# A change to a kernel

A Trainium2 kernel in raw Bass. Each change is traced through the code before it is run; then its result is given, and at the end why.

## The inputs

From the reference program:

~~~python
D_MODEL = 1024
BATCH = 1
SEQ = 256
DEPTH = 2
CHUNK = 64
NORM_EPS = 1e-6
ROPE_BASE = 10000.0
RET_HEADS = 4
RET_DK = 128
RET_DV = 128
RET_QK_W = RET_HEADS * RET_DK
RET_W = RET_HEADS * RET_DV
RET_GN_EPS = 1e-5
RWKV_HEAD = 64
RWKV_HEADS = 8
RWKV_W = RWKV_HEADS * RWKV_HEAD
RWKV_DECAY_LORA = 64
RWKV_AAA_LORA = 64
RWKV_GATE_LORA = 160
RWKV_GN_EPS = 64e-5
RWKV_SPLITS = (RWKV_W, 2 * RWKV_W, 3 * RWKV_W, 3 * RWKV_W + RWKV_DECAY_LORA, 3 * RWKV_W + RWKV_DECAY_LORA + RWKV_AAA_LORA)
RWKV_COLS = 3 * RWKV_W + RWKV_DECAY_LORA + RWKV_AAA_LORA + RWKV_GATE_LORA
MLA_HEADS = 8
MLA_Q_LORA = 256
MLA_KV_LORA = 128
MLA_NOPE = 64
MLA_ROPE = 32
MLA_V = 64
MLA_W = MLA_HEADS * MLA_V
Q_BLOCK = 128
N_BRANCH = 3
BRANCH_W = 512
IN_SIZES = (RET_QK_W, RET_QK_W, RET_W, RET_W, RWKV_COLS, MLA_Q_LORA, MLA_KV_LORA + MLA_ROPE, N_BRANCH * D_MODEL)
IN_SPLITS = tuple(np.cumsum(IN_SIZES)[:-1].tolist())
IN_COLS = sum(IN_SIZES)
D_FF = 2816
N_EXPERTS = 8
TOP_K = 2
~~~

The reference program's inputs, by name, type and shape:

~~~text
x: float32 [1, 256, 1024]
positions: int32 [1, 256]
attn_norm: float32 [2, 1024]
w_in: float32 [2, 1024, 7360]
rwkv_mu: float32 [2, 1824]
rwkv_w0: float32 [2, 512]
rwkv_w2: float32 [2, 64, 512]
rwkv_a0: float32 [2, 512]
rwkv_a2: float32 [2, 64, 512]
rwkv_g2: float32 [2, 160, 512]
rwkv_k_k: float32 [2, 512]
rwkv_k_a: float32 [2, 512]
rwkv_r_k: float32 [2, 8, 64]
rwkv_lnx_w: float32 [2, 512]
mla_q_norm: float32 [2, 256]
mla_w_qb: float32 [2, 256, 768]
mla_kv_norm: float32 [2, 128]
mla_w_kvb: float32 [2, 128, 1024]
w_branch: float32 [2, 3, 512, 1024]
w_o: float32 [2, 1024, 1024]
ffn_norm: float32 [2, 1024]
ffn_w_gate: float32 [1, 1024, 2816]
ffn_w_up: float32 [1, 1024, 2816]
ffn_w_down: float32 [1, 2816, 1024]
moe_router: float32 [1, 1024, 8]
moe_w_gate: float32 [1, 8, 1024, 3584]
moe_w_up: float32 [1, 8, 1024, 3584]
moe_w_down: float32 [1, 8, 3584, 1024]
final_norm: float32 [1024]
~~~

## The kernel

This version passes the check below. Parts that the changes do not touch are left out, as marked.

~~~python
import numpy as np
import concourse.bass as bass
from concourse import mybir
F32 = mybir.dt.float32
I32 = mybir.dt.int32
ALU = mybir.AluOpType
ACT = mybir.ActivationFunctionType
AX = mybir.AxisListType
P = 128
SEQ, D, DEPTH, CHUNK = 256, 1024, 2, 64
T = SEQ // P
KD = D // P
RH, RW = 4, 512
NH, HD, W = 8, 64, 512
LORA = 288
# ... lines 16 to 19 left out
DECAY = float(np.exp(-0.5))
EPS = 1e-6
RING = 3
BANKS = 8
# ... lines 24 to 31 left out
C_RET, C_RWKV, C_MLA, C_GATE = 0, 2048, 2048 + RWCOLS, 2048 + RWCOLS + MLAC
def constants():
    i = np.arange(P)
    same = (i[:, None] // CHUNK) == (i[None, :] // CHUNK)
    s, t = i[:, None], i[None, :]
    c = {"ident": np.eye(P)}
    c["ones"] = np.ones((P, P))
    c["upto"] = (s <= t)
    c["chunk_upto"] = (s <= t) & same
    c["chunk_sel"] = np.stack([i < CHUNK, i >= CHUNK], 1)
    sc, tc = s % CHUNK, np.arange(CHUNK)[None, :]
    strict, incl = sc < tc, sc <= tc
    c["pair_mask"] = np.concatenate([-1.0 * strict, incl, -1.0 * strict, incl], 1)
    b = DIAG
    lv = []
    while b < CHUNK:
        lv.append((sc // (2 * b) == tc // (2 * b)) & ((sc // b) % 2 == 1) & ((tc // b) % 2 == 0))
        b *= 2
    c["levels"] = np.concatenate([x.astype(np.float64) for x in lv], 1)
    c["same_block"] = (s // DIAG == t // DIAG)
    c["chunk_block"] = (sc // DIAG == tc // DIAG)
    c["in_block"] = (i[:, None] % DIAG == np.arange(DIAG)[None, :])
    c["block_parity"] = np.stack([i // DIAG % 2 == 0, i // DIAG % 2 == 1], 1)
    g = np.arange(SEQ)
    lg = np.log(1.0 - 2.0 ** (-5.0 - np.arange(RH)))
    ret = []
    for h in range(RH):
        m = np.exp(lg[h] * np.abs(g[None, :] - i[:, None])) * 128 ** -0.5
        ret.append(m * (i[:, None] // CHUNK <= g[None, :] // CHUNK))
    c["ret_mask"] = np.concatenate(ret, 1)
    c["mla_mask"] = np.where(i[None, :] // CHUNK <= i[:, None] // CHUNK, 0.0, -1e30)
    c["slots"] = np.tile(np.arange(P, dtype=np.float64), (P, 1))
    f32 = np.float32
    inv = [f32(1.0) / (f32(10000.0) ** (np.arange(0, d, 2, dtype=f32) / f32(d))) for d in (128, ROPE)]
    c["inv_freq"] = np.tile(np.concatenate(inv), (P, 1))
    c["experts"] = np.tile(np.arange(NE, dtype=np.float64), (P, 1))
    c["earlier"] = np.tile((np.arange(NE)[None, :] < np.arange(NE)[:, None]).reshape(1, -1), (P, 1))
    out, at = {}, 0
    for k, v in c.items():
        v = v.astype(np.float32)
        out[k] = (at, v.shape[1])
        at += v.shape[1]
    return out, np.ascontiguousarray(np.concatenate([v.astype(np.float32) for v in c.values()], 1))
CONST_AT, CONST = constants()
LEVELS = int(np.log2(CHUNK // DIAG))
VECTORS = ["mu", "w0", "a0", "k_k", "k_a", "r_k", "lnx"]
VEC_AT = {"mu": (0, RWCOLS)}
# ... lines 79 to 84 stand in the diff
TWO_PI += [_c2, float(np.float32(_left - _c2))]
ROUND = 1.5 * 2 ** 23
BRANCHES = (0, 2, 1)
def panels():
    out = []
    for l in range(DEPTH):
# ... lines 91 to 100 left out
IN_PANELS = [(C_RWKV + 1536, LORA), (C_RWKV, 512), (C_RWKV + 512, 512), (C_RWKV + 1024, 512),
             (0, 512), (512, 512), (1024, 512), (1536, 512), (C_MLA, MLAC)]
FFN_COLS = [512] * 5 + [256]
# ... lines 104 to 163 left out
JOB_AT = {n: i for i, (n, _) in enumerate(JOBS)}
def place_jobs():
    bank_of, before, last = {}, {}, {b: -1 for b in range(BANKS)}
    for k, (name, _) in enumerate(JOBS):
# ... lines 168 to 176 left out
BANK_OF, BEFORE = place_jobs()
ITEM = moe_jobs()
ITEM_AT = {n: i for i, (n, _) in enumerate(ITEM)}
PANELS = panels()
# ... lines 181 to 188 left out
class Own:
# ... lines 190 to 192 left out
    def step(self, ins, sem=None):
        sem = sem or self.step_sem
        self.count[id(sem)] = self.count.get(id(sem), 0) + 1
        ins.then_inc(sem, 1)
        self.last = (sem, self.count[id(sem)])
# ... lines 198 to 203 left out
class Signals:
    def __init__(self, nc):
        new = nc.alloc_semaphore
        self.ident_loaded = new("ident_loaded")
        self.const_loaded = new("const_loaded")
# ... lines 209 to 215 stand in the diff
        self.i_hi_ready = new("i_hi_ready")
        self.i_lo_ready = new("i_lo_ready")
        self.i_half_used = new("i_half_used")
        self.i_x_hi_ready = new("i_x_hi_ready")
        self.i_x_lo_ready = new("i_x_lo_ready")
# ... lines 221 to 283 left out
        self.y_pairs_done = new("y_pairs_done")
        self.route_exp = new("route_exp")
        self.route_diff = new("route_diff")
        self.mask_ready = new("mask_ready")
        self.items_ready = new("items_ready")
# ... lines 289 to 296 stand in the diff
        size = -(-int(np.prod(shape[1:])) * 4 // 32) * 32
        if where is None:
            where = at[0]
            at[0] += size
        return nc.alloc_sbuf_tensor_at(name, shape, dt, offset=where)
    h = sb("h", [P, T, D])
    hnT_at = at[0]
    hnT = sb("hnT", [P, KD, SEQ])
    hn_at = at[0]
    hn = sb("hn", [P, T, D])
    y_ret = sb("y_ret", [P, T, W], where=hn_at)
    y_mla = sb("y_mla", [P, T, W], where=hn_at + 4096)
    ring_at = at[0]
# ... lines 310 to 317 stand in the diff
    pos_f = sb("pos_f", [P, T])
    stat = sb("stat", [P, 8, 16])
    den = sb("den", [P, NH, T])
    smax = sb("smax", [P, NH, T])
    decay_end = sb("decay_end", [P, T, 4, 2])
    router = sb("router", [P, KD, NE])
    E = at[0]
    vec = sb("vec", [P, VEC_COLS])
    pr_at = at[0]
    pr = sb("pr", [P, T, RWCOLS])
    scratch = at[0]
# ... lines 329 to 333 left out
    ec_at = at[0]
# ... lines 335 to 339 left out
    B = at[0]
# ... lines 341 to 343 left out
    ix_hi = sb("ix_hi", [P, KD, SEQ], F32R, where=ec_at - 4096)
    ix_lo = sb("ix_lo", [P, KD, SEQ], F32R, where=ec_at + 4096)
# ... lines 346 to 348 left out
    mkT = [sb(f"mkT{g}", [P, 4, SEQ], where=w) for g, w in enumerate((B + 8192, B + 24576))]
# ... lines 350 to 371 left out
    merged = sb("merged", [P, T, D], where=B)
    sigs = [sb(f"sig{n}", [P, 2, T, 512], where=w) for n, w in enumerate((E, E + 8192, ec_at))]
# ... lines 374 to 377 left out
    gT_hi = sb("gT_hi", [P, KD, SEQ], F32R, where=B + 16384)
    gT_lo = sb("gT_lo", [P, KD, SEQ], F32R, where=B + 8192)
    gT = sb("gT", [P, KD, SEQ], where=hnT_at)
    k_hi = [sb(f"k_hi{n}", [P, QUARTER], F32R, where=w) for n, w in enumerate(
        (B + 24576, B + 28672, B + 32768, B + 36864, B + 40960, scratch + 8192, B + 53248, ec_at - 4096))]
    gx_hi = sb("gx_hi", [P, KD, SEQ], F32R, where=B + 16384)
    gx_lo = sb("gx_lo", [P, KD, SEQ], F32R, where=hnT_at)
    g_hi = [sb(f"g_hi{n}", [P, QUARTER], F32R, where=w) for n, w in enumerate(
# ... lines 386 to 390 left out
    fxT = sb("fxT", [P, KD, SEQ], where=B + 45056)
    f_hi = sb("f_hi", [P, 4, HALF], F32R, where=pr_at)
    fx_hi = sb("fx_hi", [P, KD, SEQ], F32R, where=hnT_at)
    fx_lo = sb("fx_lo", [P, KD, SEQ], F32R, where=ec_at)
# ... lines 395 to 397 left out
    xg_hi = sb("xg_hi", [P, KD, P], F32R, where=X + 49152)
    xg_lo = sb("xg_lo", [P, KD, P], F32R, where=X + 53248)
# ... lines 400 to 406 left out
    ey_hi = sb("ey_hi", [P, D], F32R, where=X + 97280)
    ey_lo = sb("ey_lo", [P, D], F32R, where=X + 108544)
# ... lines 409 to 415 left out
    fin = sb("fin", [P, T, D], where=X)
    fgain = sb("fgain", [P, D], where=X + 104448)
# ... lines 418 to 429 left out
    banks = [nc.alloc_psum_tensor(f"bank{i}", [P, 512], F32) for i in range(BANKS)]
    s = Signals(nc)
    x_loaded = [nc.alloc_semaphore(f"x{t}_loaded") for t in range(T)]
    slot_loaded = [nc.alloc_semaphore(f"slot{i}_loaded") for i in range(RING)]
# ... lines 434 to 438 left out
    NPAN = len(PANELS)
    def product(eng, job):
        eng.wait_ge(s.product_ready, JOB_AT[job] + 1)
        return banks[BANK_OF[job]]
# ... lines 443 to 445 left out
    def used_up(n):
        kind, l, j, _ = PANELS[n]
        if kind == "ffn_down" and j < 5:
            return s.f_half_used, 12 + 2 * (j + 1)
        job = {"in": f"in{j}_1.{l}", "ffn_gate": f"fg{j}1.0", "ffn_up": f"fu{j}1.0", "ffn_down": "fd11.0",
               "lora": f"g1.{l}", "mla": f"mk11.{l}", "gate": f"gt{2 * j + 1}.{l}",
               "branch": f"br{j}11.{l}", "o": f"o{j}1.{l}"}[kind]
        return s.product_ready, JOB_AT[job] + 1
    FIRST_FFN = next(m for m, p in enumerate(PANELS) if p[0] == "ffn_gate")
    def ffn_half(q, ring=ring):
        width = FFN_COLS[q // 4] * 4 if q < 24 else FFN_COLS[(q - 24) // 2] // P * D // 2
        return ring[:, (FIRST_FFN + q // 2) % RING, width * (q % 2):width * (q % 2) + width], width
    NIN = 2 * len(IN_PANELS)
    def in_half(l, q, ring=ring):
        width = IN_PANELS[q // 2][1] * KD // 2
        return ring[:, (PANELS.index(("in", l, q // 2, 1))) % RING, width * (q % 2):width * (q % 2) + width], width
# ... lines 462 to 471 left out
    def g_quarter(l, n, ring=ring):
        return ring[:, PANELS.index(("gate", l, n // 4, 1)) % RING, QUARTER * (n % 4):QUARTER * (n % 4) + QUARTER]
# ... lines 474 to 478 left out
    def g_panel_loaded(eng, l, n):
        if n % 4 == 0:
            m = PANELS.index(("gate", l, n // 4, 1))
            eng.wait_ge(slot_loaded[m % RING], panel_loaded(m))
    def k_quarter(l, n, ring=ring):
        m = PANELS.index((("branch", l, 1, 1), ("o", l, 1, 1))[n // 4])
        return ring[:, m % RING, QUARTER * (n % 4):QUARTER * (n % 4) + QUARTER], m
    def ahead(eng, job):
        eng.wait_ge(s.product_ready, len(JOBS) + AHEAD - (len(ITEM) - 1 - ITEM_AT[job]))
        return banks[ITEM_AT[job] % BANKS]
    def half_used(q, item):
        before, q = (1, q + 2 * EP) if q < 0 else (0, q)
# ... lines 491 to 495 left out
    def panel_loaded(n):
        return 16 * sum(PANELS[m][3] for m in range(n + 1) if m % RING == n % RING)
    def rows(w):
        return w.rearrange("(p c) n -> p c n", p=P)
# ... lines 500 to 503 left out
    @block.sync
    def _(sp):
        sp.dma_start(cst[:, 0:P], const[:, 0:P]).then_inc(s.ident_loaded, 16)
        sp.dma_start(h[:, 0, :], x[0, 0:P, :]).then_inc(x_loaded[0], 16)
# ... lines 508 to 515 stand in the diff
                sp.wait_ge(*used_up(n - RING))
            slot = ring[:, n % RING, :]
            sem = slot_loaded[n % RING]
            def cols(w, c0, width):
# ... lines 520 to 526 stand in the diff
            elif kind == "lora":
                sp.dma_start(slot[0:64, 0:512], rwkv_w2[l]).then_inc(sem, 16)
                sp.dma_start(slot[64:128, 0:512], rwkv_a2[l]).then_inc(sem, 16)
                sp.dma_start(slot[:, 512:1024], rwkv_g2[l, 0:128, :]).then_inc(sem, 16)
                sp.dma_start(slot[0:32, 1024:1536], rwkv_g2[l, 128:160, :]).then_inc(sem, 16)
            elif kind == "mla":
                sp.dma_start(slot[:, 0:1536].rearrange("p (c n) -> p c n", c=2), rows(mla_w_qb[l])).then_inc(sem, 16)
                sp.dma_start(slot[:, 1536:2560], mla_w_kvb[l]).then_inc(sem, 16)
            elif kind == "branch":
                cols(w_branch[l, j], 0, D)
            elif kind == "o":
                cols(w_o[l], 512 * j, 512)
            elif kind == "ffn_gate":
                cols(ffn_w_gate[0], 512 * j, FFN_COLS[j])
            elif kind == "ffn_up":
                cols(ffn_w_up[0], 512 * j, FFN_COLS[j])
            else:
                cols(ffn_w_down[0, 512 * j:512 * j + FFN_COLS[j], :], 0, D)
        def expert_panels(e, item):
            for m in range(EP):
                i = (NPAN + m) % RING
                if m < RING:
                    sp.wait_ge(*used_up(NPAN - RING + m))
                sp.wait_ge(s.lo_ready, item * (2 * EP) + (2 * RING + 2 * (m - RING + 1)))
                if m < 14:
                    w = (moe_w_gate, moe_w_up)[m % 2][0, bass.ds(e, 1), :, 512 * (m // 2):512 * (m // 2) + 512]
                    k, order = KD, "o (c p) n -> p (o c) n"
                else:
                    w = moe_w_down[0, bass.ds(e, 1), 512 * (m - 14):512 * (m - 14) + 512, :]
                    k, order = 4, "o (p c) n -> p (o c) n"
                sp.dma_start(ring[:, i, :].rearrange("p (c n) -> p c n", c=k),
                             w.rearrange(order, p=P)).then_inc(slot_loaded[i], 16)
        with sp.Fori(0, SURE) as item:
            expert_panels(item, item)
        sp.wait_ge(s.items_ready, 1)
        n_items = sp.value_load(items[0:1, 24:25], min_val=SURE, max_val=SURE + 3)
        with sp.If(n_items > SURE):
            with sp.Fori(SURE, n_items) as item:
                e = sp.value_load(items[0:1, bass.ds(item + 12, 1)], min_val=0, max_val=NE - 1)
                expert_panels(e, item)
            sp.nop()
        with sp.Else():
            sp.nop()
        sp.wait_ge(s.lo_ready, n_items * (2 * EP) + (2 * RING + 2 * (1 - RING)))
        sp.dma_start(ring[:, NPAN % RING, :].rearrange("p (c n) -> p c n", c=KD),
                     moe_w_gate[0, 0, :, 0:512].rearrange("(c p) n -> p c n", p=P)).then_inc(slot_loaded[NPAN % RING], 16)
        for t in range(T):
            sp.wait_ge(s.fin_ready, t + 1)
            sp.dma_start(out[0, t * P:(t + 1) * P, :], fin[:, t, :]).then_inc(s.out_stored, 16)
        sp.wait_ge(s.out_stored, 16 * T)
    @block.gpsimd
    def _(pool):
        for t in range(T):
            pool.dma_start(pos_i[:, t:t + 1], positions[:, t * P:(t + 1) * P].rearrange("a p -> p a"))\
                .then_inc(s.pos_loaded, 16)
        pool.dma_start(router[:], moe_router[0].rearrange("(c p) n -> p c n", p=P)).then_inc(s.router_loaded, 16)
# ... lines 583 to 593 left out
        for l in range(DEPTH):
            if l:
                pool.wait_ge(s.merged_done, 2 * T * l)
            for name, w in (("mu", rwkv_mu[l]), ("w0", rwkv_w0[l]), ("a0", rwkv_a0[l]), ("k_k", rwkv_k_k[l]),
                            ("k_a", rwkv_k_a[l]), ("r_k", rwkv_r_k[l].rearrange("h d -> (h d)")),
                            ("lnx", rwkv_lnx_w[l])):
# ... lines 600 to 639 left out
        pool.dma_start(fgain[:], final_norm.partition_broadcast(P)).then_inc(s.fgain_loaded, 16)
    @block.scalar
    def _(act):
# ... lines 643 to 650 left out
            act.wait_ge(s.var_ready, T * m + t + 1)
            own.step(A.activation(factor(m, t), factor(m, t), ACT.Sqrt), s.root_ready)
        def copy_out(job, dst, cols=None, rows_=P, scale=1.0):
            b = product(act, job)
            src = b[0:rows_, 0:cols or 512]
# ... lines 656 to 677 stand in the diff
                elif l and q < 2:
                    act.wait_ge(s.f_half_used, 18 + 4 * q)
                own.step(A.activation(i_hi[:, (q + 1) % 4, 0:width], src, ACT.Copy), s.i_hi_ready)
            if l:
                in_hi(0)
                in_hi(1)
            for t in range(T):
# ... lines 685 to 687 left out
                for u in range(2):
                    four, tok = slice(4 * u, 4 * u + 4), slice(t * P, (t + 1) * P)
# ... lines 690 to 697 left out
            for j, (c0, width) in enumerate(IN_PANELS):
# ... lines 699 to 703 left out
                for t in range(T):
                    if j < 4:
                        o = 1536 if j == 0 else 512 * (j - 1)
                        dst = pr[:, t, o:o + width]
                    elif j < 8:
# ... lines 709 to 711 left out
                    copy_out(f"in{j}_{t}.{l}", dst, width, scale=factor(2 * l, t))
# ... lines 713 to 716 left out
                if j < 4:
# ... lines 718 to 720 left out
                    act.dma_start(prev[16:P, :, o:o + width], pr[15:P - 1, :, o:o + width])\
                        .then_inc(shift_loaded[j], 16)
                    act.dma_start(prev[1:16, :, o:o + width], pr[0:15, :, o:o + width])\
                        .then_inc(shift_loaded[j], 16)
                    act.dma_start(prev[0:1, 1, o:o + width], pr[P - 1:P, 0, o:o + width])\
# ... lines 726 to 746 left out
            copy_out(f"g0.{l}", gg[:, 0, :])
            own.step(A.activation(gx_hi[:], hnT[:], ACT.Copy), s.gx_hi_ready)
            copy_out(f"g1.{l}", gg[:, 1, :])
            for t in range(T):
# ... lines 751 to 757 stand in the diff
                    ins = A.activation(cT[:, i, t * P:(t + 1) * P], b[:, i * P:(i + 1) * P], ACT.Copy,
                                       scale=mgain[:, l, i:i + 1])
                    own.step(ins) if i < 2 else own.free(ins, f"cT{t}.{l}")
            read_out(act, f"z1.{l}")
# ... lines 762 to 821 left out
            def gn_root(m, c0):
                act.wait_ge(s.gn_var_ready, 3 * l + m + 1)
                own.step(A.activation(stat[:, 4, c0:c0 + 8], stat[:, 4, c0:c0 + 8], ACT.Sqrt), s.gn_root_ready)
            def turned_tile(t):
                b, tok = product(act, f"yT1{t}.{l}"), slice(t * P, (t + 1) * P)
# ... lines 827 to 835 left out
            def merged_high(t):
                own.settle()
                for u in range(2):
                    part = slice(4 * u, 4 * u + 4), slice(t * P, (t + 1) * P)
                    own.step(A.activation(gT_hi[:, part[0], part[1]], gT[:, part[0], part[1]], ACT.Copy),
# ... lines 841 to 895 left out
            def ffn_high(q):
                src, width = ffn_half(q)
# ... lines 898 to 902 left out
                own.step(A.activation(f_hi[:, q % 4, 0:width], src, ACT.Copy), s.f_hi_ready)
# ... lines 904 to 952 left out
        def gathered_hi(eng_wait):
            for u in range(2):
                b = eng_wait(f"gx{u}")
                for i in range(4):
                    ins = A.activation(xg_hi[:, 4 * u + i, :], b[:, i * P:(i + 1) * P], ACT.Copy,
                                       scale=gains[:, 1, 1, 4 * u + i:4 * u + i + 1])
# ... lines 959 to 966 left out
        with act.Fori(0, n_items) as item:
            def item_product(job, back=0):
                act.wait_ge(s.product_ready, item * len(ITEM) + (len(JOBS) + AHEAD + ITEM_AT[job] + 1 - back))
                return banks[ITEM_AT[job] % BANKS]
            def hi(q):
                if q % 2 == 0:
                    m = q // 2
                    i = (NPAN + m) % RING
                    before = 16 * sum(PANELS[n][3] for n in range(NPAN) if n % RING == i)
# ... lines 976 to 1002 left out
        def last_product(job):
            act.wait_ge(s.product_ready, n_items * len(ITEM) + (len(JOBS) + AHEAD + ITEM_AT[job] + 1 - len(ITEM)))
            return banks[ITEM_AT[job] % BANKS]
# ... lines 1006 to 1012 left out
    def _(pe):
# ... lines 1014 to 1016 left out
        def bank(job):
            k = BEFORE[job]
            if k >= 0:
                e = JOBS[k][1]
                pe.wait_ge(freed[e], freed_count(k, e))
            return banks[BANK_OF[job]]
        def panel(kind):
            n = used[0]
            assert PANELS[n][0] == kind, (n, PANELS[n], kind)
# ... lines 1026 to 1028 left out
        def panel_of(kind, l, j):
            n = PANELS.index((kind, l, j, 1))
# ... lines 1031 to 1035 left out
        def transpose_rows(job, src, t, u, blocks=False):
            b = bank(job)
            for i in range(4):
                n = 4 * u + i
                cols = slice(n * P, n * P + P) if blocks else slice(n, D, KD)
                ins = TR(b[:, i * P:(i + 1) * P], src[:, t, cols], ident)
# ... lines 1042 to 1047 left out
        def project(job, lhs, slot, k, width, t, c0=0, row=None):
            b = bank(job)
            w = slot[:, 0:k * (row or width)].rearrange("p (c n) -> p c n", c=k)
            for c in range(k):
                ins = M(b[:, 0:width], lhs[:, c, t * P:(t + 1) * P], w[:, c, c0:c0 + width], start=c == 0,
                        stop=c == k - 1)
            done(ins)
        def three(dst, x, hi, lo, c, t, cols, start, stop):
            tok = slice(t * P, (t + 1) * P)
            for n, (a, v) in enumerate(((x[0], hi), (x[0], lo), (x[1], hi))):
                ins = M(dst, a[:, c, tok], v[:, cols], start=start and n == 0, stop=stop and n == 2,
                        skip_group_check=True)
            return ins
        def keep_on(dst, n):
# ... lines 1062 to 1068 stand in the diff
                    read_out(pe, f"fd1{t}.{l - 1}")
                else:
# ... lines 1071 to 1076 stand in the diff
                    for t in range(T):
                        b = bank(f"loT{t}.{l}")
                        TR(b[:, 0:128], pr[:, t, 1536:1664], ident)
                        TR(b[:, 128:256], pr[:, t, 1664:1792], ident)
                        done(TR(b[0:32, 256:384], pr[:, t, 1792:1824], ident))
# ... lines 1082 to 1085 left out
                for r, t in order:
# ... lines 1087 to 1091 left out
                    for c in range(4):
                        ins = three(bs[t][:, 0:width], (ix_hi, ix_lo), i_hi[:, (q + 1) % 4, :], lo, 4 * r + c, t,
                                    slice(width * c, width * c + width), r + c == 0, r == 1 and c == 3)
                    if r:
                        done(ins)
                    elif t == T - 1:
                        ins.then_inc(s.i_half_used, 1)
            slot = panel("lora")
            for t in range(T):
                read_out(pe, f"loT{t}.{l}")
                done(M(bank(f"z{t}.{l}")[:], loT[0:64, t, 0:128], slot[0:64, 0:512], start=True, stop=True))
                done(M(bank(f"a{t}.{l}")[:], loT[64:128, t, 0:128], slot[64:128, 0:512], start=True, stop=True))
                b = bank(f"g{t}.{l}")
                M(b[:], loT[:, t, 128:256], slot[:, 512:1024], start=True, stop=False)
                done(M(b[:], loT[0:32, t, 256:384], slot[0:32, 1024:1536], start=False, stop=True))
# ... lines 1107 to 1124 left out
            slot = panel("mla")
            read_out(pe, f"cT1.{l}")
            for t in range(T):
                for u in range(2):
                    project(f"mq{t}{u}.{l}", cT, slot, 2, 384, t, 384 * u, 768)
            read_out(pe, f"sR3.{l}")
            for t in range(T):
                b = bank(f"oR{t}.{l}")
                for i in range(RH):
                    o = b[:, i * P:(i + 1) * P]
                    cols = slice(i * P, (i + 1) * P)
                    if t == 0:
                        ins = M(o, sR[:, i, 0:128], raw[:, 2, 0, cols], start=True, stop=True)
                    else:
                        M(o, sR[:, i, 128:256], raw[:, 2, 0, cols], start=True, stop=False)
                        ins = M(o, sR[:, i, 256:384], raw[:, 2, 1, cols], start=False, stop=True)
                done(ins)
            for t in range(T):
                for u in range(2):
                    done(M(bank(f"mk{t}{u}.{l}")[:], cT[:, 2, t * P:(t + 1) * P],
                           slot[:, 1536 + 512 * u:2048 + 512 * u], start=True, stop=True))
# ... lines 1146 to 1156 left out
            def gate_units(a, b_):
                for m in range(a, b_):
# ... lines 1159 to 1167 left out
                    dst = banks[BANK_OF[f"gt{n // 4 * 2 + t}.{l}"]]
                    ins = three(dst[:], (gx_hi, gx_lo), g_hi[G_PLACE[n]], g_quarter(l, n, ring_lo), x, t,
                                slice(512 * c, 512 * c + 512), x == 0, x == KD - 1)
                    if x == KD - 1:
                        done(ins)
                    elif r == 3:
# ... lines 1174 to 1177 left out
            for q, src in enumerate((mq, mk)):
# ... lines 1179 to 1190 left out
            def turn_mixer_inputs(t):
                for hp in range(4):
                    b = bank(f"kT{t}{hp}.{l}")
                    for i, (src, c0) in enumerate(scan_in):
                        ins = TR(b[:, i * P:(i + 1) * P], src[:, t, c0 + hp * P:c0 + (hp + 1) * P], ident)
# ... lines 1196 to 1240 left out
            def branch_slot(n):
                slot = panel_of("branch", l, n)
# ... lines 1243 to 1566 left out
        keep_on(banks[ITEM_AT["gx0"] % BANKS], 4)
        pe.wait_ge(s.hn_ready, T)
        pe.wait_ge(s.sel_ready, 1)
        gather(lambda job: banks[ITEM_AT[job] % BANKS])
        for u in range(2):
            done(M(banks[ITEM_AT[f"ed{u}"] % BANKS][:], ident, cst[:, 0:512], start=True, stop=True))
        pe.wait_ge(s.items_ready, 1)
        n_items = pe.value_load(items[0:1, 24:25], min_val=SURE, max_val=SURE + 3)
        def scatter(item, b_of):
            for u in range(2):
                pe.wait_ge(s.freed_vec, item * IF["vec"] + (LOOP_FR["vec"] - 1 + u))
                for t in range(T):
                    b = b_of(f"sc{u}{t}")
                    for i, part in enumerate((ey_hi, ey_lo)):
                        ins = M(b[:], selT[:, t * P:(t + 1) * P], part[:, 512 * u:512 * u + 512], start=i == 0,
                                stop=i == 1)
                    done(ins)
        with pe.Fori(0, n_items) as item:
# ... lines 1585 to 1592 left out
            def item_bank(job):
# ... lines 1594 to 1600 left out
                return banks[k % BANKS]
            def three(dst, x_hi, x_lo, b, k, start, stop):
                pairs = ((x_hi, w_hi[:, b, k]), (x_hi, w_lo[:, b, k]), (x_lo, w_hi[:, b, k]))
                for n, (a, w) in enumerate(pairs):
# ... lines 1605 to 1615 left out
            for j in range(7):
                for g, name in enumerate(("eg", "eu")):
                    b = item_bank(f"{name}{j}")
                    for r in range(2):
# ... lines 1620 to 1623 left out
                        for c in range(4):
                            x = 4 * r + c
                            ins = three(b[:], xg_hi[:, x, :], xg_lo[:, x, :], q % PARTS,
                                        slice(512 * c, 512 * c + 512), x == 0, x == KD - 1)
# ... lines 1628 to 1639 left out
            for j in range(7):
# ... lines 1641 to 1643 left out
                for r in range(2):
                    q = 28 + 2 * j + r
                    half(q)
                    for u, b in enumerate((b0, b1)):
                        for c in range(2):
                            x = 4 * j + 2 * r + c
                            ins = three(b[:], ehT_hi[:, x, :], ehT_lo[:, x, :], q % PARTS,
                                        slice(D * c + 512 * u, D * c + 512 * u + 512), x == 0, x == 27)
# ... lines 1652 to 1658 left out
        scatter(n_items, lambda job: banks[ITEM_AT[job] % BANKS])
    @block.vector
    def _(dve):
# ... lines 1662 to 1666 left out
        def norm_variance(m, t):
            dve.wait_ge(s.sumsq_ready, T * m + t + 1)
            step(V.tensor_scalar(factor(m, t), factor(m, t), 1.0 / D, EPS, ALU.mult, ALU.add), s.var_ready)
# ... lines 1670 to 1672 left out
        def transposed(name, l, g, t, u, dst):
            b = product(dve, f"{name}{t}{u}.{l}")
            free(tt(dst[:, 4 * u:4 * u + 4, t * P:(t + 1) * P], b[:].rearrange("p (c n) -> p c n", c=4),
                    wide(gains[:, l, g, 4 * u:4 * u + 4], P), ALU.mult), f"{name}{t}{u}.{l}")
# ... lines 1677 to 1680 left out
        def group_variance(y, squares, c0, width, eps):
            mean, var = stat[:, 3, c0:c0 + 8], stat[:, 4, c0:c0 + 8]
            v = y.rearrange("p t (g e) -> p (t g) e", e=width)
            sq = squares.rearrange("p t (g e) -> p (t g) e", e=width)
            step(V.reduce_sum(mean, v, AX.X))
            settle()
            step(V.tensor_scalar(mean, mean, 1.0 / width, None, ALU.mult))
            settle()
            step(tt(v, v, wide(mean, width), ALU.subtract))
# ... lines 1690 to 1694 left out
            step(V.tensor_scalar(var, var, 1.0 / width, eps, ALU.mult, ALU.add), s.gn_var_ready)
        def group_scale(y, c0, width, m):
            var = stat[:, 4, c0:c0 + 8]
            v = y.rearrange("p t (g e) -> p (t g) e", e=width)
            dve.wait_ge(s.gn_root_ready, m + 1)
            step(V.reciprocal(var, var))
            settle()
            step(tt(v, v, wide(var, width), ALU.mult))
# ... lines 1703 to 1709 stand in the diff
                lo, _ = in_half(l, q, ring_lo)
                step(tt(lo, src, i_hi[:, (q + 1) % 4, 0:width].bitcast(F32), ALU.subtract), s.i_lo_ready)
            def ix_low(t, u):
                four, tok = slice(4 * u, 4 * u + 4), slice(t * P, (t + 1) * P)
                dve.wait_ge(s.i_x_hi_ready, 2 * T * l + 2 * t + u + 1)
# ... lines 1715 to 1743 left out
            if l == 0:
# ... lines 1745 to 1751 left out
                step(V.tensor_scalar(cosT[:], sinT[:], 1.0 / (2 * np.pi), ROUND, ALU.mult, ALU.add))
# ... lines 1753 to 1755 left out
                for part in TWO_PI:
                    step(V.scalar_tensor_tensor(out=sinT[:], in0=cosT[:], scalar=-part, in1=sinT[:], op0=ALU.mult,
                                                op1=ALU.add))
                    settle()
                half_pi, pi = float(np.float32(np.pi / 2)), 3.1415925
                turn = rope_tmp[:, 0:160].rearrange("p (t n) -> p t n", t=T)
                step(V.tensor_scalar(turn, sinT[:], half_pi, -2 * np.pi, ALU.is_gt, ALU.mult))
# ... lines 1763 to 1767 left out
            for j, (a, b_) in enumerate(((1536, RWCOLS), (0, 512), (512, 1024), (1024, 1536))):
# ... lines 1769 to 1844 left out
            for t in range(T):
                b = banks[BANK_OF[f"cum{t}.{l}"]]
# ... lines 1847 to 1911 left out
            def merged_low(t):
                dve.wait_ge(s.k_x_hi_ready, 4 * l + 2 * t + 2)
                for u in range(2):
                    part = slice(4 * u, 4 * u + 4), slice(t * P, (t + 1) * P)
                    step(tt(gT_lo[:, part[0], part[1]], gT[:, part[0], part[1]],
                            gT_hi[:, part[0], part[1]].bitcast(F32), ALU.subtract), s.m_lo_ready)
            def finish_tile(t):
                one = slice(t, t + 1)
# ... lines 1920 to 1928 left out
            for t in range(T):
# ... lines 1930 to 1936 left out
                for c0 in range(0, P, 2 * DIAG):
                    q = slice(c0, c0 + 2 * DIAG)
                    step(V.tensor_copy(pairs32[q, :, :], m1[q, :, c0 % CHUNK:c0 % CHUNK + 2 * DIAG]))
# ... lines 1940 to 1946 left out
                for g in range(2):
                    four = slice(4 * g, 4 * g + 4)
# ... lines 1949 to 1962 left out
                for g in range(2):
                    four = slice(4 * g, 4 * g + 4)
# ... lines 1965 to 1972 left out
                for lv in range(LEVELS):
                    for g in range(2):
                        four = slice(4 * g, 4 * g + 4)
# ... lines 1976 to 1978 left out
                    for g in range(2):
                        four = slice(4 * g, 4 * g + 4)
# ... lines 1981 to 1994 left out
                for n in (2 * t, 2 * t + 1):
                    o = slice(64 * (n % 2), 64 * (n % 2) + 64)
# ... lines 1997 to 2037 left out
            def ffn_low(q):
                src, width = ffn_half(q)
                dve.wait_ge(s.f_hi_ready, q + 1)
                lo, _ = ffn_half(q, ring_lo)
                step(tt(lo, src, f_hi[:, q % 4, 0:width].bitcast(F32), ALU.subtract), s.f_lo_ready)
# ... lines 2043 to 2045 left out
            if l == DEPTH - 1:
                V.tensor_copy(smax[:, 1, :], smax[:, 0, :]).then_inc(s.lo_ready, 2 * RING)
            fx = fxT if l == 0 else hnT
            def fx_low(t, u):
                four, tok = slice(4 * u, 4 * u + 4), slice(t * P, (t + 1) * P)
                dve.wait_ge(s.f_x_hi_ready, 2 * t + u + 1)
# ... lines 2052 to 2058 stand in the diff
            add_to_h(f"o01.{l}", 1, 0)
            for u in range(2):
                transposed("fT", l, 1, 0, u, fx)
            for u in range(2 if l == 0 else 0):
                fx_low(0, u)
# ... lines 2064 to 2074 left out
            if l == 0:
                for q in range(2, 36):
# ... lines 2077 to 2089 left out
                    if q % 4 == 2 and 10 <= q <= 30:
                        j = (q - 10) // 4
                        k = FFN_COLS[j] // P
                        for t in range(T):
                            b = product(dve, f"hT{j}{t}.0")
                            dve.wait_ge(s.f_x_hi_ready, 4 + T * j + t + 1)
                            tok = slice(t * P, (t + 1) * P)
# ... lines 2097 to 2186 left out
        def gathered_lo(bank_of, n):
            for u in range(2):
                b = bank_of(f"gx{u}")
                dve.wait_ge(s.x_hi_ready, n + (u + 1))
                for i in range(4):
                    c = 4 * u + i
                    ins = V.scalar_tensor_tensor(out=xg_lo[:, c, :], in0=b[:, i * P:(i + 1) * P],
                                                 scalar=gains[:, 1, 1, c:c + 1], in1=xg_hi[:, c, :].bitcast(F32),
                                                 op0=ALU.mult, op1=ALU.subtract)
                ins.then_inc(s.freed_vec, 1)
        def down_out(bank_of, n):
            for u in range(2):
                cols = slice(512 * u, 512 * u + 512)
                b = bank_of(f"ed{u}")
                dve.wait_ge(s.ey_hi_ready, n + (u + 1))
                tt(ey_lo[:, cols], b[:], ey_hi[:, cols].bitcast(F32), ALU.subtract).then_inc(s.freed_vec, 1)
# ... lines 2203 to 2210 left out
        with dve.Fori(0, n_items) as item:
            next_column = dve.value_load(items[0:1, bass.ds(item + 1, 1)], min_val=0, max_val=NE * T + NE - 1)
            def item_product(job):
                dve.wait_ge(s.product_ready, item * len(ITEM) + (len(JOBS) + AHEAD + ITEM_AT[job] + 1))
                return banks[ITEM_AT[job] % BANKS]
            def before(job):
                dve.wait_ge(s.product_ready,
                            item * len(ITEM) + (len(JOBS) + AHEAD - len(ITEM) + ITEM_AT[job] + 1))
                return banks[ITEM_AT[job] % BANKS]
# ... lines 2220 to 2251 left out
        def final(job):
# ... lines 2253 to 2256 left out
            return banks[ITEM_AT[job] % BANKS]
# ... lines 2258 to 2261 left out
        for t in range(T):
            norm_variance(4, t)
            norm_factor(4, t)
            dve.wait_ge(s.freed_vec, n_items * IF["vec"] + (LOOP_FR["vec"] + 3 + t))
            settle()
# ... lines 2267 to 2285 stand in the diff
    args.append(nc.dram_tensor("const_dram", CONST.shape, F32, kind="ExternalInput").ap())
    args.append(nc.dram_tensor("out_dram", (1, SEQ, D), F32, kind="ExternalOutput").ap())
    build(nc, *args)
    r = run_bass_kernel_spmd(nc, [arrays], core_ids=[0])
    return r.results[0]["out_dram"]
~~~

## The check

Each version is built for the chip and then run in the instruction-level simulator with its race detector on. The run must end, and the outputs must be finite and agree with the reference within bounds. A version can fail by a data race, a semaphore race, a deadlock, NaN or inf, wrong values, a read of memory that it has not written, or a refusal by the build. The simulator fills memory that was never written with NaN and refuses most reads of bytes that still belong to an earlier tile.

## Change 1, to the kernel above

~~~diff
--- before.py
+++ after.py
@@ -79,6 +79,7 @@
 for _n, _v in enumerate(VECTORS[1:]):
     VEC_AT[_v] = (RWCOLS + _n * W, W)
 VEC_COLS = RWCOLS + 6 * W
+GAIN_COLS = DEPTH * (2 * KD + 3)
 TWO_PI = [6.28125]
 _left = 2 * np.pi - TWO_PI[0]
 _c2 = float(np.round(_left * 2 ** 20) / 2 ** 20)
@@ -209,7 +210,7 @@
         self.pos_loaded = new("pos_loaded")
         self.mu_loaded = new("mu_loaded")
         self.vec_loaded = new("vec_loaded")
-        self.first_gain_loaded = new("first_gain_loaded")
+        self.early_loaded = new("early_loaded")
         self.gain_loaded = new("gain_loaded")
         self.router_loaded = new("router_loaded")
         self.fgain_loaded = new("fgain_loaded")
@@ -289,8 +290,8 @@
         self.sel_ready = new("sel_ready")
         self.ey_hi_ready = new("ey_hi_ready")
         self.fin_ready = new("fin_ready")
-def build(nc, x, positions, attn_norm, w_in, rwkv_mu, rwkv_w0, rwkv_w2, rwkv_a0, rwkv_a2, rwkv_g2, rwkv_k_k,
-          rwkv_k_a, rwkv_r_k, rwkv_lnx_w, mla_q_norm, mla_w_qb, mla_kv_norm, mla_w_kvb, w_branch, w_o, ffn_norm,
+def build(nc, x, positions, all_gains, w_in, rwkv_mu, rwkv_w0, rwkv_w2, rwkv_a0, rwkv_a2, rwkv_g2, rwkv_k_k,
+          rwkv_k_a, rwkv_r_k, rwkv_lnx_w, mla_w_qb, mla_w_kvb, w_branch, w_o,
           ffn_w_gate, ffn_w_up, ffn_w_down, moe_router, moe_w_gate, moe_w_up, moe_w_down, final_norm, const, out):
     at = [-(-int(nc.sbuf_base) // 64) * 64]
     def sb(name, shape, dt=F32, where=None):
@@ -310,8 +311,9 @@
     ring = sb("ring", [P, RING, SLOT])
     ring_lo = sb("ring_lo", [P, RING, SLOT], F32R, where=ring_at)
     cst = sb("cst", [P, CONST.shape[1]])
-    gains = sb("gains", [P, DEPTH, 2, KD])
-    mgain = sb("mgain", [P, DEPTH, 3])
+    gain_cols = sb("gain_cols", [P, GAIN_COLS])
+    gains = gain_cols[:, 0:DEPTH * 2 * KD].rearrange("p (l g c) -> p l g c", l=DEPTH, g=2)
+    mgain = gain_cols[:, DEPTH * 2 * KD:].rearrange("p (l c) -> p l c", l=DEPTH)
     cosT = sb("cosT", [P, T, 80])
     sinT = sb("sinT", [P, T, 80])
     pos_i = sb("pos_i", [P, T], I32)
@@ -508,8 +510,6 @@
         for n, (kind, l, j, _) in enumerate(PANELS):
             if n == 1:
                 sp.dma_start(h[:, 1, :], x[0, P:2 * P, :]).then_inc(x_loaded[1], 16)
-                for t in range(T):
-                    sp.wait_ge(x_loaded[t], 16)
             if n == 2:
                 sp.dma_start(cst[:, P:], const[:, P:]).then_inc(s.const_loaded, 16)
             if n >= RING:
@@ -520,7 +520,12 @@
                 k = w.shape[0] // P
                 dst = slot[:, 0:k * width].rearrange("p (c n) -> p c n", c=k)
                 sp.dma_start(dst, rows(w)[:, :, c0:c0 + width]).then_inc(sem, 16)
-            if kind == "in":
+            if n == 1:
+                c0, width = IN_PANELS[j]
+                for part, loaded in ((slice(0, 4), s.early_loaded), (slice(4, KD), sem)):
+                    sp.dma_start(slot[:, part.start * width:part.stop * width].rearrange("p (c n) -> p c n", c=4),
+                                 rows(w_in[l])[:, part, c0:c0 + width]).then_inc(loaded, 16)
+            elif kind == "in":
                 cols(w_in[l], *IN_PANELS[j])
             elif kind == "gate":
                 cols(w_in[l], C_GATE + D * BRANCHES[j // 2] + 512 * (j % 2), 512)
@@ -656,22 +661,18 @@
             if len(dst.shape) == 3:
                 src = src.rearrange("p (a b) -> p a b", a=dst.shape[1])
             own.free(A.activation(dst, src, ACT.Copy, scale=scale), job)
-        act.dma_start(gains[:, 0, 0, :], attn_norm[0].rearrange("(p c) -> p c", p=P)).then_inc(s.first_gain_loaded, 16)
-        for l in range(DEPTH):
-            for g, w in enumerate((attn_norm, ffn_norm)):
-                if l + g:
-                    act.dma_start(gains[:, l, g, :], w[l].rearrange("(p c) -> p c", p=P)).then_inc(s.gain_loaded, 16)
-            act.dma_start(mgain[:, l, 0:2], mla_q_norm[l].rearrange("(p c) -> p c", p=P)).then_inc(s.gain_loaded, 16)
-            act.dma_start(mgain[:, l, 2:3], mla_kv_norm[l].rearrange("(p c) -> p c", p=P)).then_inc(s.gain_loaded, 16)
+        act.dma_start(gain_cols[:], all_gains).then_inc(s.gain_loaded, 16)
         act.wait_ge(s.ident_loaded, 16)
         own.step(A.activation(den[:, 0, 0:1], C("ident", 0, 1), ACT.Copy))
         for l in range(DEPTH):
             if l:
-                act.wait_ge(s.gain_loaded, 16 * (4 * DEPTH - 1))
+                act.wait_ge(s.gain_loaded, 16)
             def in_hi(q):
                 src, width = in_half(l, q)
-                if q % 2 == 0:
-                    n = PANELS.index(("in", l, q // 2, 1))
+                n = PANELS.index(("in", l, q // 2, 1))
+                if q % 2 == 0 and n == 1:
+                    act.wait_ge(s.early_loaded, 16)
+                elif q % 2 == 0 or n == 1:
                     act.wait_ge(slot_loaded[n % RING], panel_loaded(n))
                 if q > 3:
                     in_half_used(act, l, q - 4)
@@ -751,7 +752,7 @@
                 for q in range(2):
                     copy_out(f"rT{q}{t}.{l}", qkT[:, q, :, t, :])
             if l == 0:
-                act.wait_ge(s.gain_loaded, 16 * (4 * DEPTH - 1))
+                act.wait_ge(s.gain_loaded, 16)
             for t in range(T):
                 b = product(act, f"cT{t}.{l}")
                 for i in range(3):
@@ -1062,7 +1063,7 @@
             for _ in range(n):
                 M(dst[:, 0:128], ident, ident, start=True, stop=True)
         pe.wait_ge(s.ident_loaded, 16)
-        keep_on(bank("nT00.0"), 14)
+        keep_on(bank("nT00.0"), 5)
         for l in range(DEPTH):
             for t in range(T):
                 if l:
@@ -1071,6 +1072,8 @@
                     pe.wait_ge(x_loaded[t], 16)
                 for u in range(2):
                     transpose_rows(f"nT{t}{u}.{l}", h, t, u)
+                if l == 0:
+                    keep_on(banks[BANK_OF["in0_0.0"]], (8, 2)[t])
             for j, (_, width) in enumerate(IN_PANELS):
                 if j == 8:
                     pe.wait_ge(s.lora_act_ready, l + 1)
@@ -1703,7 +1706,7 @@
             settle()
         for l in range(DEPTH):
             if l == 0:
-                dve.wait_ge(s.first_gain_loaded, 16)
+                dve.wait_ge(s.gain_loaded, 16)
             def in_lo(q):
                 src, width = in_half(l, q)
                 dve.wait_ge(s.i_hi_ready, NIN * l + q + 1)
@@ -2052,7 +2055,7 @@
                 step(tt(fx_lo[:, four, tok], fxT[:, four, tok], fx_hi[:, four, tok].bitcast(F32), ALU.subtract),
                      s.f_x_lo_ready)
             if l == 0:
-                dve.wait_ge(s.gain_loaded, 16 * (4 * DEPTH - 1))
+                dve.wait_ge(s.gain_loaded, 16)
             add_to_h(f"o00.{l}", 0, 0)
             merged_low(1)
             add_to_h(f"o10.{l}", 0, 1)
@@ -2267,19 +2270,27 @@
             own.step(V.scalar_tensor_tensor(out=fin[:, t, :], in0=h[:, t, :], scalar=factor(4, t), in1=fgain[:],
                                             op0=ALU.mult, op1=ALU.mult), s.fin_ready)
     blk.__exit__(None, None, None)
-_INS = ["x", "positions", "attn_norm", "w_in", "rwkv_mu", "rwkv_w0", "rwkv_w2", "rwkv_a0", "rwkv_a2", "rwkv_g2",
-        "rwkv_k_k", "rwkv_k_a", "rwkv_r_k", "rwkv_lnx_w", "mla_q_norm", "mla_w_qb", "mla_kv_norm", "mla_w_kvb",
-        "w_branch", "w_o", "ffn_norm", "ffn_w_gate", "ffn_w_up", "ffn_w_down", "moe_router", "moe_w_gate",
-        "moe_w_up", "moe_w_down", "final_norm"]
+_INS = ["x", "positions", "gains", "w_in", "rwkv_mu", "rwkv_w0", "rwkv_w2", "rwkv_a0", "rwkv_a2", "rwkv_g2",
+        "rwkv_k_k", "rwkv_k_a", "rwkv_r_k", "rwkv_lnx_w", "mla_w_qb", "mla_w_kvb", "w_branch", "w_o",
+        "ffn_w_gate", "ffn_w_up", "ffn_w_down", "moe_router", "moe_w_gate", "moe_w_up", "moe_w_down", "final_norm"]
+def gain_columns(attn_norm, ffn_norm, mla_q_norm, mla_kv_norm):
+    cols = []
+    for l in range(DEPTH):
+        cols.append(attn_norm[l].reshape(P, KD))
+        cols.append(ffn_norm[l].reshape(P, KD) if l == 0 else ffn_norm[l].reshape(KD, P).T)
+    for l in range(DEPTH):
+        cols += [mla_q_norm[l].reshape(P, 2), mla_kv_norm[l].reshape(P, 1)]
+    return np.ascontiguousarray(np.concatenate(cols, 1))
 def kernel(**inputs):
     import concourse.bacc as bacc
     from concourse.bass_utils import run_bass_kernel_spmd
     nc = bacc.Bacc("TRN2", target_bir_lowering=False, num_devices=1)
     arrays, args = {}, []
     for name in _INS:
-        a = np.ascontiguousarray(inputs[name])
-        if name == "ffn_norm":
-            a = np.ascontiguousarray(np.stack([a[0], a[1].reshape(KD, P).T.reshape(D)]))
+        if name == "gains":
+            a = gain_columns(*(np.asarray(inputs[n]) for n in ("attn_norm", "ffn_norm", "mla_q_norm", "mla_kv_norm")))
+        else:
+            a = np.ascontiguousarray(inputs[name])
         arrays[f"{name}_dram"] = a
         args.append(nc.dram_tensor(f"{name}_dram", a.shape, mybir.dt.from_np(a.dtype), kind="ExternalInput").ap())
     arrays["const_dram"] = CONST
~~~

### Trace

1. Hunks in order.
 - `GAIN_COLS`: a new constant.
 - Semaphore `first_gain_loaded` becomes `early_loaded`.
 - The `build` signature loses four norms and gains `all_gains`.
 - `gains` and `mgain` become views of one SBUF tensor, `gain_cols`.
 - sync: the `x_loaded` waits before panel 1 go.
 - sync: panel 1 is loaded by two DMAs, on `early_loaded` and `slot_loaded[1]`.
 - scalar: many gain DMAs become one, and the `gain_loaded` targets become 16.
 - scalar: `in_hi` waits per half for n == 1.
 - tensor: 14 dummy matmuls become 5, and 8 and 2 more go into the bank of `in0_0.0`.
 - vector: two gain waits become 16.
 - Host: `_INS`, `gain_columns` and the `kernel` loop.

2. Layout. `GAIN_COLS` = 2*(2*8+3) = 38. Columns 0:32 become l=2, g=2, c=8; columns 32:38 become l=2, c=3. Formerly `gains` took 128 bytes and `mgain` 24 padded to 32, 160 in all. Now 152 bytes pad to 160. Every later address, `E`, `B` and the absolute `where` offsets included, stays put. The views are access patterns instead of handles, and printed uses such as `gains[:, l, g, 4 * u:4 * u + 4]` and `mgain[:, l, i:i + 1]` only slice them. Innermost step stays 1 and dim 0 is still the partition.

3. Host values. Does the packed array hold the same numbers? The old DMA took `"(p c) -> p c"`, so element (p,c) was w[p*8+c]; `reshape(P, KD)` gives that. For `ffn_norm[1]` the old host code stored `reshape(KD, P).T.reshape(D)`, so (p,c) was w[c*128+p]; the new `.T` gives the same. Column order is attn0, ffn0, attn1, ffn1, which is l outer, g inner. The tail is q0 (2), kv0 (1), q1 (2), kv1 (1), matching `mgain[:, l, 0:2]` and `2:3`. Values agree.

4. Argument order. `_INS` runs x, positions, gains, w_in, seven entries from mu to k_k without the MLA norms, then k_a, r_k, lnx_w, mla_w_qb, mla_w_kvb, w_branch, w_o, the three ffn weights, the router, the three moe weights, final_norm. The `build` signature lists the same sequence, with const and out appended after it. No position is off by one. The removed names have no printed use left.

5. Gain semaphore. One DMA `act.dma_start(gain_cols[:], all_gains)` adds 16 in total, and all four waits are 16. By the Trainium skill's DMA page only the full 16 says that all data landed, and no second DMA shares this count. The vector engine waits at l == 0, before `transposed` reads `gains[:, 0, 0, ...]`; the wait now covers all layers. The scalar engine waits before the `cT` activations with `mgain` scale. A stale 16*(4*DEPTH-1) = 112 target would hang; the three printed ones are all changed.

6. Removed `x_loaded` waits on sync. Did any reader of h lean on them? The tensor engine keeps `pe.wait_ge(x_loaded[t], 16)` before each tile's transposes. The scalar sum-of-squares lines are left out, so their wait is not visible; the removed waits only held back sync's own issue and reached other engines no sooner than panel 1's load. h has its own bytes, and panel 1 goes to ring bytes not used before. The DMAs now compete for bandwidth, which is speed only. x tiles keep separate semaphores.

7. Panel 1, sync side. For n == 1, j is 1 and `IN_PANELS[1]` has width 512. The first DMA writes slot columns 0:2048 from c = 0..3, the second 2048:4096 from c = 4..7. Shapes are [128, 4, 512] on both sides. Old `cols` wrote the same element places with k = 8. `slot_loaded[1]` still rises by 16, which is what `panel_loaded(1)` counts if `PANELS[1][3]` is 1, as `PANELS.index(("in", l, q // 2, 1))` requires. The next load in the slot, panel 4, makes 32 as before. The two DMAs have separate semaphores, so each reader must be checked.

8. Panel 1, readers. `in_half(0, 2)` has width 512*8//2 = 2048 and takes columns 0:2048; `in_half(0, 3)` takes 2048:4096. In `in_hi`:
 - q=0: n=0, even, waits on slot 0.
 - q=1: n=0, odd, no wait, the earlier one covers it.
 - q=2: n=1, waits `early_loaded` 16.
 - q=3: the `elif ... or n == 1` arm waits `slot_loaded[1]` 16.
 - q=4: n=2, waits on slot 2.
 - q=17: odd, covered by q=16.
 - Layer 1: n is never 1, so the old path holds.
 Does `in_lo(2)` overwrite bytes still arriving? It waits `i_hi_ready` q+1 = 3 and writes `ring_lo` columns 0:2048 only, while the late DMA fills the other half. The halves are disjoint.

9. The tensor engine's use of panel 1. `panel` hides its wait in left-out lines. The printed matmuls, however, take `i_hi[:, (q + 1) % 4, :]` and `lo`, both made after the scalar engine's `early_loaded` wait. Refill by panel 4 waits `used_up(1)`, the product `in1_1.0`, which follows both halves' consumption; thus the early DMA is ordered before the overwrite through scalar, vector and tensor.

10. Dummy matmuls. `keep_on(banks[BANK_OF["in0_0.0"]], (8, 2)[t])` writes columns 0:128 without calling `bank`, so no freed wait stands there. Could this bank be read by the vector engine as an earlier job's? At l == 0 the jobs issued before it are `nT00`, `nT01`, `nT10` and `nT11`, four jobs over 8 banks, with `last` starting at -1 for all. The choosing lines of `place_jobs` are left out; nothing printed puts `in0_0.0` on a used bank while four are fresh. If it reused an nT bank, the vector read would collide, and the PSUM page says such a collision is an error.

11. Residue of the dummies. They leave an identity product in columns 0:128 with bits set. The first real matmul of `in0_0.0` has `start=r + c == 0`, and `three` passes it at n == 0. By the Trainium skill's PSUM page that clears the bank's bits and overwrites, so nothing adds to the residue. The dummies carry no increment, so `product_ready` is unchanged; these matmuls' PSUM writes land in issue order. `ident` is waited on before the first of them.

12. Operands of the dummies are those of the old `keep_on`: [128,128] stationary and moving, one bank, 512 bytes out. The extra load on the scalar queue is one DMA of 152 bytes per partition, with no dtype cast.

13. Weighing. Layout, values, counts and half indices agree. The riskiest new access is the write to the bank of `in0_0.0`, with the placement unseen and only a fresh bank making it safe; next is the early half, closed by `act.wait_ge(s.early_loaded, 16)` at q = 2. No printed line leads to a failure, so the forecast is that the run ends with correct values.

Verdict before the run: it passes the check (chance of passing: 90 in 100).

### Result

The version passed the check. It also gave the right result on a Trainium2 chip.

## Why change 1 passed

A near version read memory that it had not written, or went out of bounds:

~~~text
RuntimeError: Attempt to read data for sbuf tensor gains_58 (id: 15) accessed memory that's potentially conflicting with
  - gain_cols_57 (line 302, 
~~~

From that version to this one:

~~~diff
--- before.py
+++ after.py
@@ -312,8 +312,7 @@
     ring_lo = sb("ring_lo", [P, RING, SLOT], F32R, where=ring_at)
     cst = sb("cst", [P, CONST.shape[1]])
-    gains_at = at[0]
     gain_cols = sb("gain_cols", [P, GAIN_COLS])
-    gains = sb("gains", [P, DEPTH, 2, KD], where=gains_at)
-    mgain = sb("mgain", [P, DEPTH, 3], where=gains_at + DEPTH * 2 * KD * 4)
+    gains = gain_cols[:, 0:DEPTH * 2 * KD].rearrange("p (l g c) -> p l g c", l=DEPTH, g=2)
+    mgain = gain_cols[:, DEPTH * 2 * KD:].rearrange("p (l c) -> p l c", l=DEPTH)
     cosT = sb("cosT", [P, T, 80])
     sinT = sb("sinT", [P, T, 80])
~~~

The place most easily broken is the packing of the gains. One DMA, `act.dma_start(gain_cols[:], all_gains)`, writes 38 columns, and the engines read them through `gains` and `mgain`. Here both names are slices of the one tensor: `gain_cols[:, 0:DEPTH * 2 * KD].rearrange(...)` covers columns 0:32 and `gain_cols[:, DEPTH * 2 * KD:]` covers 32:38. A read through either is therefore a read of `gain_cols`, ordered after its DMA by the `gain_loaded` waits of 16.

The near version allocated `gains` and `mgain` as separate tensors with `where=gains_at`, over the same bytes. Addresses and values would have matched, but the message refuses a read of `gains_58` as conflicting with `gain_cols_57`: bytes written under one tensor name were read under another. The rule comes from the message and the stated check, which refuses a read of bytes that still belong to an earlier tile. The two versions differ only in those lines, so the views remove the refusal.

The split load of panel 1 holds too: `in_hi` waits `early_loaded` for q = 2 and `slot_loaded` for q = 3, one semaphore per DMA, as the Trainium skill's DMA page advises.

The trace in hindsight. The forecast was right. Step 2 came nearest to the deciding point: it noted that `gains` and `mgain` become access patterns instead of handles, but tested only layout and slicing, not that a read through a second tensor over the same bytes would be refused. Step 5 supplied the order of DMA and readers. Recounted: 38 columns, 152 bytes padded to 160, halves 0:2048 and 2048:4096, `in_lo(2)` waiting for 3, and the old target 112 all agree. A slip: step 12 calls the gain DMA an extra load on the scalar queue, while it replaces the eight gain DMAs issued there before; nothing else rests on it. Step 10 rested on the left-out lines of `place_jobs`, step 6 on the left-out sum-of-squares wait; the passing run shows no fault from either of them, in the simulator and on the chip.

To carry over. When several small loads are packed into one SBUF tensor, check that the old names are views of that tensor and not new tensors allocated over its bytes, because this simulator refuses most reads under a name that did not write the bytes.
